# A change to a kernel

A Trainium2 kernel in Tile. Each change is traced through the code before it is run; then its result is given, and at the end why.

## The inputs

From the reference program:

~~~python
D_MODEL = 1024
BATCH = 1
SEQ = 256
DEPTH = 2
MLSTM_INNER = 2 * D_MODEL
MLSTM_HEADS = 4
MLSTM_HEAD_DIM = MLSTM_INNER // MLSTM_HEADS
MLSTM_CONV = 4
QKV_BLOCK = 4
MLSTM_CHUNK = 128
S5_GROUP = 16
S5_GROUPS = D_MODEL // S5_GROUP
S5_STATE = 64
S5_CHUNK = 128
DT_MIN = 0.001
DT_MAX = 0.1
D_FF = 2816
N_EXPERTS = 8
TOP_K = 2
N_EVEN = (DEPTH + 1) // 2
N_ODD = DEPTH // 2
DEEPNORM_ALPHA = (2 * DEPTH) ** 0.25
DEEPNORM_BETA = (8 * DEPTH) ** -0.25
LN_EPS = 1e-5
GRID_W = 64
CTX_LEN = 256
N_MIXERS = 3
EPS = 1e-6
ROPE_BASE = 10000.0
Q_BLOCK = 128
N_MOD = 6
MLA_HEADS = 8
MLA_NOPE = 128
MLA_ROPE = 64
MLA_V = 128
MLA_Q_RANK = 384
MLA_KV_RANK = 256
HG_HEADS = 8
HG_DK = D_MODEL // HG_HEADS
HG_DV = D_MODEL // HG_HEADS
HG_CHUNK = 64
DF_HEADS = 8
DF_DQK = D_MODEL // (2 * DF_HEADS)
DF_DV = 2 * DF_DQK
D_FF_2 = -(-(8 * D_MODEL) // (3 * 256)) * 256
N_MLA = (DEPTH + N_MIXERS - 1) // N_MIXERS
N_HG = (DEPTH + N_MIXERS - 2) // N_MIXERS
N_DF = DEPTH // N_MIXERS
def setup_inputs(seed=0):
    out = dict(first_inputs(seed))
    for name, value in second_inputs(seed + 1).items():
        if name != "x":
            out[name + "_2"] = value
    return out
def setup_inputs(seed=0):
    import zlib
    import numpy as np
    out = dict(_drawn_inputs(seed))
    spreads = {}
    factors = {'ada_b': 3.279,
     'ln_mix_g': 2.729,
     'ln_mix_b': 2.83,
     'ln_ffn_g': 2.924,
     'ln_ffn_b': 2.824,
     'mlstm_conv_b': 6.962,
     'mlstm_norm_w': 8.0,
     'mlstm_skip': 8.0,
     's5_lambda_re': 64.0,
     's5_lambda_im': 40.512,
     's5_b_re': 64.0,
     's5_b_im': 64.0,
     's5_c_re': 46.016,
     's5_c_im': 64.0,
     's5_log_dt': 55.424,
     's5_b_glu': 6.132,
     'norm1_w_2': 7.053,
     'norm2_w_2': 6.452,
     'mla_q_norm_w_2': 8.0,
     'mla_kv_norm_w_2': 8.0,
     'mla_qn_w_2': 8.0,
     'mla_qr_w_2': 8.0,
     'mla_kn_w_2': 8.0,
     'mla_kr_w_2': 8.0,
     'hg_o_norm_w_2': 27.082}
    for name, (base, spread) in spreads.items():
        noise = np.random.default_rng([zlib.crc32(name.encode()), seed]).standard_normal(out[name].shape)
        drawn = base * np.exp(spread * noise) if base else spread * noise
        out[name] = jnp.asarray(drawn.astype(out[name].dtype))
    for name, factor in factors.items():
        out[name] = (out[name] * factor).astype(out[name].dtype)
    return out
~~~

## The kernel

This version passes the check below. Parts that the changes do not touch are left out, as marked.

~~~python
import math
from contextlib import ExitStack
import numpy as np
import concourse.bass as bass
import concourse.tile as tile
from concourse import mybir
F32 = mybir.dt.float32
FR = mybir.dt.float32r
I32 = mybir.dt.int32
U32 = mybir.dt.uint32
AF = mybir.ActivationFunctionType
OP = mybir.AluOpType
AX = mybir.AxisListType
PSUM = bass.MemoryType.PSUM
P = 128
D = 1024
T = 256
NT = 2
KD = 8
FF = 2816
KF = 22
NE = 8
# ... lines 23 to 47 left out
        self.parts, self.at, self.n = [], {}, 0
# ... lines 49 to 53 left out
        self.at[name] = (self.n, f.shape[1], a.shape[0], a.shape[1:])
# ... lines 55 to 65 left out
def _c_mlstm(g):
# ... lines 67 to 82 left out
    oh = np.zeros((4, 4, P), f)
    for h in range(4):
        oh[h, h] = 1.0
# ... lines 86 to 209 left out
class Ring:
    def __init__(self, K, pre, raw, half, dma):
        self.K, self.pre, self.raw, self.half, self.dma = K, pre, raw, half, dma
        self.more, self.n = None, 0
    def load(self, src, shape):
        K = self.K
# ... lines 216 to 219 left out
                t = pool.tile([P] + list(shape), F32, name="raw2", tag="raw2", bufs=bufs)
# ... lines 221 to 225 left out
    def split(self, src, shape):
        K = self.K
        h = K.wp.tile([P] + list(shape), FR, name=self.pre + "wh", tag=self.pre + "wh", bufs=self.half)
        l = K.wp.tile([P] + list(shape), FR, name=self.pre + "wl", tag=self.pre + "wl", bufs=self.half)
        K.split(h, l, src)
        return h, l
class Kern:
    def __init__(self, tc, A, cats, ctx):
# ... lines 234 to 237 left out
        self.xp = ctx.enter_context(tc.tile_pool(name="xp", bufs=1))
        self.rp = ctx.enter_context(tc.tile_pool(name="rp", bufs=1))
        self.dp = ctx.enter_context(tc.tile_pool(name="dp", bufs=1, space=bass.MemoryType.DRAM))
        self.ps = ctx.enter_context(tc.tile_pool(name="ps", bufs=1, space=PSUM))
        self.ring = Ring(self, "", 3, 3, self.nc.sync)
# ... lines 243 to 247 left out
        self.C = self.load_cat("cst", self.cp, self.nc.sync)
# ... lines 249 to 259 left out
    def psum(self, name="mm", bufs=None):
        return self.ps.tile([P, 512], F32, name=name, tag="mm", bufs=self.n_ps)
    def split(self, h, l, src):
        self.nc.scalar.copy(h, src)
        self.nc.vector.tensor_sub(l, src, h.bitcast(F32))
# ... lines 265 to 270 left out
        V = self.nc.vector
        t = pool.tile([P, n], I32, name="rq_t", tag="rq_t", bufs=2)
        V.tensor_scalar(t, v.bitcast(I32), 1, None, op0=OP.logical_shift_right)
# ... lines 274 to 303 left out
    def flush(self):
        while self.later:
            self.tick()
# ... lines 307 to 319 left out
    def lin_xs(self, units, Xh, Xl, kt, nt, evac, n=512):
        ps = [self.psum() for _ in range(nt)]
        k = 0
        for src, per in units:
            raw = self.ring.load(src, [per, n])
            step = max(1, 1024 // n)
            for a in range(0, per, step):
                b = min(per, a + step)
                h, l = self.ring.split(raw[:, a:b], [b - a, n])
                for kk in range(b - a):
                    for t in range(nt):
                        ts = slice(t * P, (t + 1) * P)
# ... lines 332 to 337 left out
    def acc_xs(self, src, Xh, Xl, ps, first, last, per=4):
        raw = self.ring.load(src, [per, 512])
        for a in range(0, per, 2):
            h, l = self.ring.split(raw[:, a:a + 2], [2, 512])
            for kk in range(2):
                k = a + kk
                for t, p in enumerate(ps):
                    ts = slice(t * P, (t + 1) * P)
                    self.mm3(p, Xh[:, k, ts], Xl[:, k, ts], h[:, kk], l[:, kk], first and k == 0, last and k == per - 1)
        self.tick()
    def affine_T(self, srcs, G, B, dh, dl=None):
        nc = self.nc
        for kk in range(0, KD, 2):
            p = self.psum("tp")
            for j in range(2):
                for t in range(NT):
                    nc.tensor.transpose(p[:, j * T + t * P:j * T + (t + 1) * P],
                                        srcs[t][:, (kk + j) * P:(kk + j + 1) * P], self.C["ident"])
            self.affine_split(p, kk, G, B, dh, dl)
    def affine_split(self, p, kk, G, B, dh, dl=None, w=T):
# ... lines 358 to 386 left out
        self.mods, self.gates, self.ada_fin, self.ada_store = {}, {}, [], []
        self.ada_todo = [(l, ch, hf) for l in range(4) for ch in range(6) for hf in range(2)]
    def ada_pump(self, n):
        nc = self.nc
        for _ in range(min(n, len(self.ada_todo))):
# ... lines 392 to 401 left out
            acc = self.xp.tile([P, 512], F32, name="ada_acc", tag="ada_acc", bufs=2)
# ... lines 403 to 407 left out
    def ada_finish(self):
# ... lines 409 to 412 left out
        l, ch, hf, c0, w, acc = self.ada_fin.pop(0)
# ... lines 414 to 424 left out
        if hf == 0:
            self.gates[l, ch] = self.dp.tile([w, D], F32, name=f"gate{l}{ch}")
# ... lines 427 to 429 left out
        bt = self.xp.tile([2, 512], F32, name="ada_bt", tag="ada_bt", bufs=1)
# ... lines 431 to 449 left out
        V = self.nc.vector
# ... lines 451 to 462 left out
    def stats(self, n=2):
        return self.xp.tile([P, NT, n, 6], F32, name="st", tag="st", bufs=2)
# ... lines 465 to 471 left out
        V = nc.vector
# ... lines 473 to 480 left out
    def ln_affine(self, x, st, g, b):
        V, S, Po = self.nc.vector, self.nc.scalar, self.nc.gpsimd
# ... lines 483 to 489 left out
        own = [(0, halves[0]), (0, halves[1]), (1, halves[0])]
# ... lines 491 to 505 left out
    def xtile(self, name):
        return self.xp.tile([P, NT, D], F32, name=name, tag="x", bufs=2)
    def uT(self):
        h = self.xp.tile([P, KD, T], FR, name="uTh", tag="uTh", bufs=1)
        l = self.xp.tile([P, KD, T], FR, name="uTl", tag="uTl", bufs=1)
        return h, l
# ... lines 512 to 518 left out
    def mlstm(self, start, evac_out, before_out):
        nc, tc, A, C = self.nc, self.tc, self.A, self.C
        V, S, Te = nc.vector, nc.scalar, nc.tensor
        with ExitStack() as st:
            mp = st.enter_context(tc.tile_pool(name="ml", bufs=1))
# ... lines 524 to 531 left out
            def gate_maps():
                G = mp.tile([P, 32, 32], F32, name="G")
                V.memset(G, 0.0)
                for i, n in enumerate("qkv"):
                    wg = mp.tile([P, 16, 4, 8], F32, name="wg", tag="hn", bufs=2)
# ... lines 537 to 546 left out
            uh, ul = start()
            xm = mp.tile([P, 16, T], F32, name="xm")
            xc = mp.tile([P, 16, T], F32, name="xc")
            for u in range(8):
# ... lines 551 to 564 left out
                if u == 2:
                    G = gate_maps()
# ... lines 567 to 579 left out
            a, mx, on = ip, fp, e
# ... lines 581 to 595 left out
            for t in range(NT):
                ts = slice(t * P, (t + 1) * P)
# ... lines 598 to 601 left out
            acc = [[self.psum("acc") for _ in range(NT)] for _ in range(2)]
# ... lines 603 to 684 left out
            def turned(h):
# ... lines 686 to 688 left out
                for t in range(NT):
                    ts = slice(t * P, (t + 1) * P)
# ... lines 691 to 723 left out
    def swiglu(self, uh, ul, w13, w2, w2t, evac_out):
        nc, tc = self.nc, self.tc
        with ExitStack() as st:
            fp = st.enter_context(tc.tile_pool(name="ff", bufs=1))
            acc = [[self.psum("acc") for _ in range(NT)] for _ in range(2)]
# ... lines 729 to 756 left out
        V, S = nc.vector, nc.scalar
        k = cos
        V.tensor_scalar(k, ph, 1.0 / (2 * math.pi), 12582912.0, op0=OP.mult, op1=OP.add)
        V.tensor_scalar(k, k, 12582912.0, None, op0=OP.subtract)
# ... lines 761 to 764 left out
        S.activation(cos, cos, AF.Sin, bias=self.halfpi, scale=-1.0)
        S.activation(sin, ph, AF.Sin)
    def s5_prep(self, sp, tp):
        V, S = self.nc.vector, self.nc.scalar
        self.K5 = self.load_cat("cs5c", sp)
        K = self.load_cat("cs5", tp)
# ... lines 771 to 774 left out
        def t32(name):
            return tp.tile([P, 32], F32, name=name)
# ... lines 777 to 794 left out
        kk = tp.tile([P, 6, 32], F32, name="kk")
# ... lines 796 to 799 left out
        V.tensor_tensor(den, den, t0, op=OP.add)
# ... lines 801 to 803 left out
        V.tensor_tensor(t0, t0, t1, op=OP.add)
        V.tensor_tensor(kr, t0, den, op=OP.mult)
        V.tensor_tensor(t0, pi[:, 1], K["lr"], op=OP.mult)
        V.tensor_tensor(t1, am, K["li"], op=OP.mult)
        V.tensor_tensor(t0, t0, t1, op=OP.subtract)
        V.tensor_tensor(ki, t0, den, op=OP.mult)
# ... lines 810 to 819 left out
        V.tensor_scalar(th4, th, 4.0, None, op0=OP.mult)
# ... lines 821 to 825 left out
        tiles = {}
# ... lines 827 to 840 left out
    def s5_weights(self, i):
        nc, C, K, sp = self.nc, self.C, self.K5, self.sp
        V, S, Te = nc.vector, nc.scalar, nc.tensor
# ... lines 844 to 856 left out
        for g in range(2):
            q = slice(64 * g, 64 * g + 64)
            V.tensor_tensor(e["Cr"][q, :, :, g], m[0][q], m[1][q], op=OP.subtract)
            V.scalar_tensor_tensor(e["Ci"][q, :, :, g], m[2][q], -1.0, m[3][q], op0=OP.mult, op1=OP.subtract)
        Win = sp.tile([P, 2, 4, P], F32, name="Win", bufs=2)
        for c, nm in ((0, "Er"), (1, "Ei")):
            p = self.psum("Win")
            for j in range(4):
                Te.transpose(p[:, j * P:(j + 1) * P], e[nm][:, j].rearrange("p s g h -> p (s g h)"), C["ident"])
            nc.any.tensor_copy(Win[:, c], p.rearrange("p (j s) -> p j s", j=4))
        p = self.psum("L")
        for c, (el, er) in enumerate((("Er", "Cr"), ("Ei", "Ci"))):
            for j in range(4):
                for s in range(4):
                    w = P - 32 * s
                    Te.matmul(p[32 * s:32 * s + 32, j * P + 32 * s:(j + 1) * P],
# ... lines 873 to 875 left out
                              skip_group_check=True)
        pv = p.rearrange("p (j s) -> p j s", j=4)
        for s in range(4):
            q = slice(32 * s, 32 * s + 32)
            nc.any.tensor_copy(e["L"][q, :, 32 * s:], pv[q, :, 32 * s:])
        for j in range(4):
            V.scalar_tensor_tensor(e["L"][:, j], C["ident"], K["d4"][:, 4 * i + j:4 * i + j + 1], e["L"][:, j],
                                   op0=OP.mult, op1=OP.add)
        return e, Win
    def s5(self, n, G, B, after_u):
        nc, tc = self.nc, self.tc
        V, S, Te, Po = nc.vector, nc.scalar, nc.tensor, nc.gpsimd
        mg, pr, pi, qr, qi, bb, cs, sn = self.p5
        with ExitStack() as st:
            sp = self.s5c = st.enter_context(tc.tile_pool(name="s5", bufs=1))
            w5 = self.w5
            uT = self.xp.tile([P, KD, T], F32, name="u5T", tag="uTh", bufs=1)
            self.affine_T([n[:, t] for t in range(NT)], G, B, uT)
            U4 = sp.tile([P, 32, 64], F32, name="U4")
            uv = uT.rearrange("p i (c s) -> p i s c", s=4)
# ... lines 896 to 900 left out
            Y = uT.rearrange("p i (r c) -> p (i r) c", r=4)
            Zs, Xs = {}, {}
            def inputs(i):
                Win = w5[i][1]
                js = slice(4 * i, 4 * i + 4)
# ... lines 906 to 911 left out
                cb_ = cs[:, None, js].to_broadcast([P, 2, 4, 64])
                sb_ = sn[:, None, js].to_broadcast([P, 2, 4, 64])
# ... lines 914 to 918 left out
                Po.tensor_tensor(ta[:, 1], ta[:, 1], tb[:, 0], op=OP.subtract)
                Zs[i] = ta, cb_, sb_
            def states(i):
# ... lines 922 to 924 left out
                for c in range(2):
                    for j in range(4):
                        V.tensor_tensor_scan(z[:, c, j], mg[:, 4, 4 * i + j:4 * i + j + 1].to_broadcast([P, 64]), ta[:, c, j],
                                             0.0, op0=OP.mult, op1=OP.add)
                X = ta
                V.tensor_tensor(tb, z, sb_, op=OP.mult)
                V.tensor_tensor(z, z, cb_, op=OP.mult)
                Po.tensor_tensor(X[:, 0], z[:, 0], tb[:, 1], op=OP.subtract)
                Po.tensor_tensor(X[:, 1], z[:, 1], tb[:, 0], op=OP.add)
                Xs[i] = X
            inputs(0)
            for i in range(8):
                e = w5[i][0]
                js = slice(4 * i, 4 * i + 4)
# ... lines 939 to 943 left out
                for j in range(4):
                    Te.matmul(pY[:, j * 64:(j + 1) * 64], lhsT=e["L"][:, j], rhs=U4[:, 4 * i + j],
                              start=(j == 0), stop=False, skip_group_check=True)
                for c, er in enumerate(("Cr", "Ci")):
                    for j in range(4):
                        Te.matmul(pY[:, j * 64 + 1:(j + 1) * 64], lhsT=e[er][:, j, 1:5].rearrange("p m g h -> p (m g h)"),
                                  rhs=Xs[i][:, c, j, 0:63], start=False, stop=(c == 1), skip_group_check=True)
# ... lines 951 to 960 left out
            gh, gl = self.uT()
            for i in range(0, 8, 4):
                self.split(gh[:, i:i + 4], gl[:, i:i + 4], gT[:, i:i + 4])
        return gh, gl
    def glu(self, gh, gl, evac_out):
        nc, A = self.nc, self.A
        V, S = nc.vector, nc.scalar
# ... lines 968 to 972 left out
        for c in range(4):
            def ev(t, p, c=c):
                f = slice(256 * c, 256 * c + 256)
                sg = gp.tile([P, 256], F32, name="glu_g")
                V.tensor_tensor(sg, p[:, 256:], bg[:, f], op=OP.add)
                S.activation(sg, sg, AF.Sigmoid)
                vl = gp.tile([P, 256], F32, name="glu_v")
                V.tensor_tensor(vl, p[:, :256], bv[:, f], op=OP.add)
                V.tensor_tensor(vl, vl, sg, op=OP.mult)
                evac_out(t, f, vl)
            self.lin_xs([(A["glu"][c, kh], 4) for kh in range(2)], gh, gl, KD, NT, ev)
            self.ada_pump(1)
            if c < 2:
                self.side()
        st.close()
    def moe(self, n, G, B, after_u, acc, meanwhile, gate, st):
        nc, tc, A, C = self.nc, self.tc, self.A, self.C
        V, S, Te, Po = nc.vector, nc.scalar, nc.tensor, nc.gpsimd
# ... lines 991 to 1021 stand in the diff
            c1 = mp.tile(sq, F32, name="c1")
            c2 = mp.tile(sq, F32, name="c2")
            V.tensor_tensor(c2, a, b, op=OP.is_equal)
            V.tensor_tensor(c1, a, b, op=OP.is_gt)
            V.tensor_tensor(c2, c2, K["lower"][:, None].to_broadcast(sq), op=OP.mult)
            V.tensor_tensor(c1, c1, c2, op=OP.add)
            rk = mp.tile([P, NT, NE], F32, name="rk")
            V.reduce_sum(rk, c1, axis=AX.X)
            sel = mp.tile([P, NT, NE], F32, name="sel")
            V.tensor_scalar(sel, rk, 2.0, None, op0=OP.is_lt)
            self.side()
            p = self.psum("pos")
            Te.matmul(p[:, 0:8], lhsT=K["before"], rhs=sel[:, 0], start=True, stop=True)
            Te.matmul(p[:, 8:16], lhsT=C["ones"], rhs=sel[:, 0], start=True, stop=False)
            Te.matmul(p[:, 8:16], lhsT=K["before"], rhs=sel[:, 1], start=False, stop=True)
            Te.matmul(p[:, 16:24], lhsT=C["ones"], rhs=sel[:, 0], start=True, stop=False)
# ... lines 1038 to 1064 stand in the diff
                for t in range(NT):
                    for j in range(n):
                        e = e0 + j
                        V.tensor_scalar(oh[:, t, j], K["slot"], ps[:, t, e:e + 1], sel[:, t, e:e + 1],
                                        op0=OP.is_equal, op1=OP.mult)
                return oh
            def gather(oh, n, own):
                w = n * P
                xh, xl = own_x() if own else self.uT()
                for kk in range(0, KD, 2):
                    p = self.psum("gx")
                    for j in range(2):
                        k = kk + j
                        for t in range(NT):
                            for c, src in enumerate((th_, tl_)):
                                Te.matmul(p[:, j * T:j * T + w], lhsT=src[:, t, k * P:(k + 1) * P],
                                          rhs=oh[:, t, :n].rearrange("p a b -> p (a b)"),
                                          start=(t == 0 and c == 0), stop=(t == 1 and c == 1))
                    self.affine_split(p, kk, G, B, xh, xl, w)
                return xh, xl
            def routes(e, oh, j):
                o32 = oh[:, :, j].bitcast(F32)
                p = self.psum("ge")
                for t in range(NT):
                    Te.matmul(p[:, 0:NE], lhsT=o32[:, t], rhs=gt[:, t], start=(t == 0), stop=(t == 1))
                for t in range(NT):
                    Te.transpose(p[:, (1 + t) * P:(2 + t) * P], o32[:, t], C["ident"])
                ge = mp.tile([P, NE], F32, name="ge", tag="ge", bufs=4)
                V.tensor_copy(ge, p[:, :NE])
                ot = mp.tile([P, NT, P], FR, name="ot", tag="ot", bufs=4)
                nc.any.tensor_copy(ot, p[:, P:3 * P])
                return ge[:, e:e + 1], ot
            def output(ys, ge, ot, g=None):
# ... lines 1098 to 1104 stand in the diff
                    S.activation(yh[:, hf], ys[hf], AF.Copy, scale=ge)
                    V.scalar_tensor_tensor(yl[:, hf], ys[hf], ge, yh[:, hf].bitcast(F32), op0=OP.mult, op1=OP.subtract)
                def back():
                    for hf in range(2):
                        f = slice(512 * hf, 512 * hf + 512)
                        for t in range(NT):
                            q = self.psum("sc")
                            Te.matmul(q, lhsT=ot[:, t], rhs=yh[:, hf], start=True, stop=False)
                            Te.matmul(q, lhsT=ot[:, t], rhs=yl[:, hf], start=False, stop=True)
                            V.tensor_tensor(acc[:, t, f], acc[:, t, f], q, op=OP.add)
                            if g is not None:
                                V.bn_stats(st[:, t, hf], acc[:, t, f])
                self.defer(back)
            def expert(e, xh, xl, route, ahead, gf=None):
                ge, ot = route
                ys = []
                def down(g, hh, hl, per):
                    if g == 0:
                        ys.extend(self.psum("ys") for _ in range(2))
                    for hf in range(2):
                        src = A["m2"][e, hf, g] if per == 4 else A["m2t"][e, hf, 0]
                        self.acc_xs(src, hh, hl, ys[hf:hf + 1], g == 0, per < 4, per)
                    if per < 4:
                        output(ys, ge, ot, gf)
                for c in range(11):
                    g, i = c // 2, c % 2
                    if i == 0:
                        hh = mp.tile([P, 4, P], FR, name="mhh", tag="mhh", bufs=3)
                        hl = mp.tile([P, 4, P], FR, name="mhl", tag="mhl", bufs=3)
                    def ev(t, p, i=i, hh=hh, hl=hl):
                        sg = mp.tile([P, 256], F32, name="msg", tag="msg", bufs=2)
                        S.activation(sg, p[:, :256], AF.Silu)
                        V.tensor_tensor(sg, sg, p[:, 256:], op=OP.mult)
                        def turn():
                            q = self.psum("mT")
                            for a in range(2):
                                Te.transpose(q[:, a * P:(a + 1) * P], sg[:, a * P:(a + 1) * P], C["ident"])
                            self.split(hh[:, 2 * i:2 * i + 2], hl[:, 2 * i:2 * i + 2],
                                       q[:, :T].rearrange("p (a b) -> p a b", a=2))
                        self.defer(turn)
                    self.lin_xs([(A["m13"][e, c, kh], 4) for kh in range(2)], xh, xl, KD, 1, ev)
                    if i == 1 or c == 10:
# ... lines 1147 to 1175 stand in the diff
                gf = gate()
                def rest():
                    for t in range(NT):
                        S.mul(n[:, t], n[:, t], ALPHA)
                        for f in (slice(0, 512), slice(512, D)):
                            Po.tensor_tensor(acc[:, t, f], acc[:, t, f], gf[:, f], op=OP.mult)
                            Po.tensor_tensor(acc[:, t, f], acc[:, t, f], n[:, t, f], op=OP.add)
                expert(e, xh, xl, route[e], {4: rest}, gf)
            self.flush()
            self.ring.more = None
    def rms(self, ss, w, n, pool):
        v = pool.tile([P, w], F32, name="rm_v", tag="rm_v", bufs=2)
        self.nc.vector.tensor_scalar(v, ss, 1.0 / n, RMS_EPS, op0=OP.mult, op1=OP.add)
        return self.rsqrt(v, w, pool)
    def squares(self):
        return self.xp.tile([P, NT, 2], F32, name="sq2", tag="sq2", bufs=4)
    def square(self, ms, x, t, hf):
        s = slice(hf * 512, (hf + 1) * 512)
        self.nc.scalar.activation(self.junk(), x[:, t, s], AF.Square, scale=D ** -0.5, accum_out=ms[:, t, hf:hf + 1])
    def junk(self):
        return self.xp.tile([P, 512], F32, name="junk", tag="aft", bufs=2)
    def rms_rows(self, ys):
        nc = self.nc
        V, S = nc.vector, nc.scalar
        n = NT * len(ys)
        ms = self.xp.tile([P, 4], F32, name="ms", tag="ms", bufs=2)[:, :n]
# ... lines 1202 to 1208 left out
        z = self.rms(ms, n, 1.0, self.xp)
# ... lines 1210 to 1212 left out
    def rms_mod_T(self, *ys):
# ... lines 1214 to 1216 left out
        for (_, G, sh, uh, ul, _), u in zip(ys, us):
            self.affine_T(u, G, sh, uh, ul)
    def add_gated(self, x, gate, sq=None):
        nc = self.nc
        def ev(t, hf, p):
            s = slice(hf * 512, (hf + 1) * 512)
            tmp = self.xp.tile([P, 512], F32, name="gtd", tag="ada_acc", bufs=2)
# ... lines 1224 to 1229 left out
    def mla_tiles(self, pool, s):
        d = {n: pool.tile([P, k, T], FR, name=n + s) for n, k in (("qh", 3), ("ql", 3), ("kh", 2), ("kl", 2))}
# ... lines 1232 to 1235 left out
    def mla_in(self, xh, xl, d, rope):
        nc, A, C = self.nc, self.A, self.C
        V, S, Te = nc.vector, nc.scalar, nc.tensor
        pa = [self.psum("pa") for _ in range(NT)]
        pb = [self.psum("pb") for _ in range(NT)]
        for g in range(4):
            raw = self.ring.load(A["a_in"][g], [2, 704])
            for kk in range(2):
                h, l = self.ring.split(raw[:, kk], [704])
                kx = 2 * g + kk
                for t in range(NT):
                    ts = slice(t * P, (t + 1) * P)
                    self.mm3(pa[t][:, :384], xh[:, kx, ts], xl[:, kx, ts], h[:, :384], l[:, :384], kx == 0, kx == 7)
                    self.mm3(pb[t][:, :320], xh[:, kx, ts], xl[:, kx, ts], h[:, 384:], l[:, 384:], kx == 0, kx == 7)
# ... lines 1250 to 1253 left out
        wr = self.row("wr")[:, :768]
        nc.gpsimd.dma_start(wr, A["a_norm"])
        ss = self.xp.tile([P, NT, 3], F32, name="ss3", tag="ss3", bufs=2)
# ... lines 1257 to 1261 left out
        z = self.rms(ss.rearrange("p t i -> p (t i)"), 6, 1.0, self.xp)
        for t, cn in enumerate(cns):
            for i, (src, n, off) in enumerate(parts[t]):
                ro = 704 if i == 2 else off
                V.scalar_tensor_tensor(cn[:, off:off + n], src, z[:, 3 * t + i:3 * t + i + 1], wr[:, ro:ro + n],
                                       op0=OP.mult, op1=OP.mult)
        yield
        for t, cn in enumerate(cns):
            ts = slice(t * P, (t + 1) * P)
            p = self.psum("cT")
            for i in range(3):
                Te.transpose(p[:, i * P:(i + 1) * P], cn[:, i * P:(i + 1) * P], C["ident"])
            self.split(d["qh"][:, :, ts], d["ql"][:, :, ts], p[:, :384].rearrange("p (k t) -> p k t", k=3))
            p = self.psum("cT")
            for i in range(2):
                Te.transpose(p[:, i * P:(i + 1) * P], cn[:, 384 + i * P:384 + (i + 1) * P], C["ident"])
            self.split(d["kh"][:, :, ts], d["kl"][:, :, ts], p[:, :256].rearrange("p (k t) -> p k t", k=2))
            kr = cn[:, 640:704]
            kd = self.xp.tile([P, 2, 64], F32, name="kd", tag="kd", bufs=2)
            if rope:
                K = self.KA
# ... lines 1283 to 1289 left out
            Te.transpose(p[:, 384:512], kd.rearrange("p a b -> p (a b)"), C["ident"])
            nc.any.tensor_copy(d["krE"][0:64, ts], p[0:64, 384:512])
            nc.any.tensor_copy(d["krO"][64:128, ts], p[64:128, 384:512])
    def mla_stream(self, d, keys, pool, o, rope, proj):
        nc, A, C, K = self.nc, self.A, self.C, self.KA
        V, S, Te, Po = nc.vector, nc.scalar, nc.tensor, nc.gpsimd
        G = {}
        def product(slab, kt, w, sh, sl):
            raw = self.ring.load(slab, [kt, w])
            ps = [self.psum("u") for _ in range(NT)]
            for a in range(0, kt, 2):
                b = min(kt, a + 2)
                h, l = self.ring.split(raw[:, a:b], [b - a, w])
                for k in range(a, b):
                    for t in range(NT):
                        ts = slice(t * P, (t + 1) * P)
                        self.mm3(ps[t][:, :w], sh[:, k, ts], sl[:, k, ts], h[:, k - a], l[:, k - a], k == 0, k == kt - 1)
# ... lines 1307 to 1371 left out
        def scores(p, j):
# ... lines 1373 to 1380 left out
            for t in range(NT):
                ts = slice(t * P, (t + 1) * P)
# ... lines 1383 to 1395 left out
            def turn():
                pt = pool.tile([P, 4, T], F32, name="pt", tag="pt", bufs=2)
                for t in range(NT):
                    ts = slice(t * P, (t + 1) * P)
# ... lines 1400 to 1403 left out
                def out():
# ... lines 1405 to 1408 left out
                    oh, ol = o(h)
# ... lines 1410 to 1441 left out
    def mla_begin(self, ap):
# ... lines 1443 to 1455 left out
        own = lambda p: (knc[:, 2 * p:2 * p + 2], vc[:, :, T * p:T * p + T])
# ... lines 1457 to 1474 left out
    def mla_layer(self, x, ap):
        G, sh = self.gain(0, 0, 0)
        uh, ul = self.uT()
# ... lines 1478 to 1483 left out
        oh, ol = self.uT()
        kv = {}
        def own(p):
# ... lines 1487 to 1489 left out
        add = []
# ... lines 1491 to 1505 left out
    def ffn_both(self, ll, lc):
        nc, A = self.nc, self.A
        V, S = nc.vector, nc.scalar
        w13, w2, w2t = A["g130"], A["g20"], A["g2t0"]
        x, xc = ll[0], lc[0]
        with ExitStack() as st:
            fp = st.enter_context(self.tc.tile_pool(name="fb", bufs=1))
            xh = fp.tile([P, KD, 2 * T], FR, name="xbh")
            xl = fp.tile([P, KD, 2 * T], FR, name="xbl")
# ... lines 1515 to 1522 left out
            acc = fp.tile([P, 4, D], F32, name="acc")
            def down(g, hh, hl, per):
                for hf in range(2):
# ... lines 1526 to 1528 left out
                    for a in range(0, per, 2):
                        h, l = self.ring.split(raw[:, a:a + 2], [2, 512])
                        for k in range(a, a + 2):
                            for t, p in enumerate(ps):
                                ts = slice(t * P, (t + 1) * P)
                                self.mm3(p, hh[:, k, ts], hl[:, k, ts], h[:, k - a], l[:, k - a], k == 0, k == per - 1)
                    self.tick()
                    for t, p in enumerate(ps):
                        a, gt, y = acc[:, t, s], gs[t // 2][:, s], (xc, x)[t // 2][:, t % 2, s]
# ... lines 1538 to 1573 left out
        nc, K = self.nc, self.KH
        V, S = nc.vector, nc.scalar
# ... lines 1576 to 1579 left out
        S.activation(e, e, AF.Exp, scale=-1.0)
        V.tensor_scalar(r, e, 1.0, None, op0=OP.add)
        V.reciprocal(r, r)
        V.tensor_tensor(e, e, r, op=OP.mult)
        V.tensor_scalar(m, d, 0.0, None, op0=OP.is_gt)
        V.tensor_tensor(d, r, e, op=OP.subtract)
        V.tensor_tensor(m, m, d, op=OP.mult)
        V.tensor_tensor(lb, e, m, op=OP.add)
        V.tensor_tensor(om, r, m, op=OP.subtract)
        self.lb, self.om = lb, om
    def hg_gates(self, p, dr, g, k, f):
        V, S = self.nc.vector, self.nc.scalar
        S.activation(f, p, AF.Sigmoid)
        S.activation(k, p, AF.Sigmoid, scale=-1.0)
# ... lines 1594 to 1598 left out
    def hg_units(self, g, X, Xc, hp, G):
        nc, C, A = self.nc, self.C, self.A
        V, S, Te = nc.vector, nc.scalar, nc.tensor
        def two(name, bufs=2):
# ... lines 1603 to 1614 left out
        def values():
# ... lines 1616 to 1623 left out
            for p, (xh, xl) in zip(ps, (Xc, X)):
                for t in range(NT):
                    ts = slice(t * P, (t + 1) * P)
# ... lines 1627 to 1659 left out
                    St = G["S", dr] = hp.tile([P, 2, P], F32, name="St", tag=f"St{dr}", bufs=2)
# ... lines 1661 to 1684 left out
    def hg_group(self, g, hp, G, hTh, hTl):
        nc, C, K = self.nc, self.C, self.KH
        V, S, Te, Po = nc.vector, nc.scalar, nc.tensor, nc.gpsimd
        def two(name, bufs=1):
# ... lines 1689 to 1741 left out
        for t in range(NT):
            ts = slice(t * P, (t + 1) * P)
            for h in range(2):
# ... lines 1745 to 1747 left out
                Te.matmul(o, lhsT=Ff[:, h, ts], rhs=G["S", 0][:, h], start=False, stop=False)
                Te.matmul(o, lhsT=Fb[:, h, ts], rhs=G["S", 1][:, h], start=False, stop=True)
# ... lines 1750 to 1752 left out
        V.reduce_sum(s4, sq.rearrange("p (h d) -> p h d", h=4), axis=AX.X)
        z = self.rms(s4, 4, float(P), hp)
        on = hp.tile([P, 4, P], F32, name="on", tag="hon", bufs=1)
        V.tensor_tensor(on, p.rearrange("p (h d) -> p h d", h=4), z[:, :, None].to_broadcast([P, 4, P]), op=OP.mult)
        yield
        p = self.psum("oT")
        for i in range(4):
            Te.transpose(p[:, i * P:(i + 1) * P], on[:, i], C["ident"])
        ho = hp.tile([P, 2, T], F32, name="ho", tag="hsq", bufs=1)
        V.scalar_tensor_tensor(ho, p.rearrange("p (h t) -> p h t", h=2), K["onw"], sg, op0=OP.mult, op1=OP.mult)
        self.split(hTh, hTl, ho)
        yield
    def hg_layer(self, ll, lc):
# ... lines 1766 to 1768 left out
        with ExitStack() as st:
# ... lines 1770 to 1772 left out
            ch = hp.tile([P, KD, T], FR, name="cTh")
            cl = hp.tile([P, KD, T], FR, name="cTl")
            uh, ul = self.uT()
            x = ll[0]
            self.rms_mod_T((lc[0], Gc, shc, ch, cl, lc[1]), (x, Gl, shl, uh, ul, ll[1]))
# ... lines 1778 to 1783 left out
            for g in range(4):
                units += self.hg_units(g, (uh, ul), (ch, cl), hp, Gs[g])
# ... lines 1786 to 1788 left out
            def out(g, hh, hl, add=add):
                raw = self.ring.load(A["h_o"][g], [2, 2, 512])
                for hf in range(2):
                    h, l = self.ring.split(raw[:, hf], [2, 512])
                    ps = [self.psum() for _ in range(NT)]
                    for k in range(2):
                        for t, p in enumerate(ps):
                            ts = slice(t * P, (t + 1) * P)
                            self.mm3(p, hh[:, k, ts], hl[:, k, ts], h[:, k], l[:, k], k == 0, k == 1)
# ... lines 1798 to 1800 left out
            for g in range(4):
                hT = [hp.tile([P, 2, T], FR, name=n, tag=n, bufs=2) for n in ("hoh", "hol")]
# ... lines 1803 to 1809 left out
            self.flush()
            out(*last, add_last)
        G, sh = self.gain(1, 3, 0)
        gl = self.gate(3, 5)
        uh, ul = self.uT()
        self.rms_mod_T((x, G, sh, uh, ul, sq))
        self.swiglu(uh, ul, A["g131"], A["g21"], A["g2t1"], self.add_gated(x, gl))
    def run(self):
# ... lines 1818 to 1821 left out
        def start():
# ... lines 1823 to 1825 left out
            uh, ul = self.uT()
            self.affine_T([x[:, t] for t in range(NT)], sc, sh, uh, ul)
            return uh, ul
# ... lines 1829 to 1833 left out
        G, B = self.fold(0, 3, 0)
        lg, lb = self.row_load(A["lnr"][0, 0]), self.row_load(A["lnr"][0, 1])
        uh, ul = self.uT()
        self.affine_T([r[:, t] for t in range(NT)], G, B, uh, ul)
        self.affine(r, lg, lb)
# ... lines 1839 to 1842 left out
        sp = s5s.enter_context(self.tc.tile_pool(name="s5w", bufs=1))
        st = self.stats()
        with self.tc.tile_pool(name="s5t", bufs=1) as tp:
            self.swiglu(uh, ul, A["f13"], A["f2"], A["f2t"], lambda t, hf, p: self.resid(r2, x, t, hf, p, gf, st))
            self.ln_finish(r2, st)
            self.s5_prep(sp, tp)
        lg, lb = self.row_load(A["lnr"][0, 2]), self.row_load(A["lnr"][0, 3])
        G, B = self.fold(1, 0, 1)
# ... lines 1851 to 1857 left out
        st4 = self.xp.tile([P, NT, 4, 6], F32, name="st4")
        gh, gl = self.s5(x, G, B, lambda: self.affine(x, lg, lb))
# ... lines 1860 to 1863 left out
        def context():
            G, sh = self.gain(0, 0, 1)
            yield
            self.rms_rows([(H["x"], H["u"], None)])
            yield
            self.affine_T(H["u"], G, sh, *H["uT"])
            yield from self.mla_in(*H["uT"], self.mla_d[0], False)
        self.beside = context()
        with self.tc.tile_pool(name="ctx", bufs=1) as cp:
            H["x"] = cp.tile([P, NT, D], F32, name="ctx")
            H["u"] = [self.row("u") for _ in range(NT)]
            nc.scalar.dma_start(H["x"], A["ctx"].rearrange("(t p) d -> p t d", p=P))
            self.glu(gh, gl, evac)
            self.ln_finish(r, st4)
        G, B = self.fold(1, 3, 2)
        def keep():
# ... lines 1880 to 1885 stand in the diff
        ap = ms.enter_context(self.tc.tile_pool(name="mla", bufs=1))
        self.beside = self.mla_begin(ap)
        self.side(2)
        self.ln_affine(x, st, lg2, lb2)
        self.side()
        both = self.mla_layer(x, ap)
        ms.close()
        both = self.ffn_both(*both)
        self.hg_layer(*both)
        return x
def build(tc, A, cats, out):
    with ExitStack() as ctx:
        K = Kern(tc, A, cats, ctx)
        x = K.run()
        K.nc.sync.dma_start(out.rearrange("(t p) d -> p t d", p=P), x)
def kernel(**inputs):
# ... lines 1902 to 1905 left out
    A = {n: nc.dram_tensor(n, a.shape, F32, kind="ExternalInput").ap() for n, a in arrays.items()}
# ... lines 1907 to 1911 left out
~~~

## The check

Each version is built for the chip and then run in the instruction-level simulator with its race detector on. The run must end, and the outputs must be finite and agree with the reference within bounds. A version can fail by a data race, a semaphore race, a deadlock, NaN or inf, wrong values, a read of memory that it has not written, or a refusal by the build. The simulator fills memory that was never written with NaN and refuses most reads of bytes that still belong to an earlier tile. Tile gives a tile its slot at its first write; tiles of one tag take their slots in the order in which the code first writes them, while other ready work may be reordered; a deadlock over slots is found when the kernel is built.

## Change 1, to the kernel above

~~~diff
--- before.py
+++ after.py
@@ -991,31 +991,37 @@
         with ExitStack() as es:
             mp = es.enter_context(tc.tile_pool(name="moe", bufs=1))
             K = self.load_cat("cmoe", mp)
+            self.ring.more = mp, 2
             th_ = mp.tile([P, NT, D], FR, name="u_h")
             tl_ = mp.tile([P, NT, D], FR, name="u_l")
-            uh, ul = self.uT()
             def own_x():
                 return [mp.tile([P, KD, T], FR, name=n_, tag=n_, bufs=1) for n_ in ("xh", "xl")]
             meanwhile(*own_x())
+            wg = mp.tile([P, KD, NE], F32, name="wg")
+            V.tensor_tensor(wg, K["wr"], G[:, :, None].to_broadcast([P, KD, NE]), op=OP.mult)
+            p = self.psum("lg")
+            lg2 = p[:, :16].rearrange("p (t e) -> p t e", t=NT)
+            for k in range(KD):
+                Te.matmul(lg2, lhsT=B[:, k:k + 1].to_broadcast([P, P]),
+                          rhs=K["wr"][:, k, None].to_broadcast([P, NT, NE]), start=(k == 0), stop=False, skip_group_check=True)
             self.side()
-            self.affine_T([n[:, t] for t in range(NT)], G, B, uh, ul)
+            nT = self.xp.tile([P, KD, T], F32, name="nT", tag="uTh", bufs=1)
+            for kk in range(0, KD, 2):
+                q = self.psum("tp")
+                for j in range(2):
+                    for t in range(NT):
+                        Te.transpose(q[:, j * T + t * P:j * T + (t + 1) * P], n[:, t, (kk + j) * P:(kk + j + 1) * P], C["ident"])
+                nc.any.tensor_copy(nT[:, kk:kk + 2], q.rearrange("p (k t) -> p k t", k=2))
             self.side()
-            wr = mp.tile([P, KD, 2, NE], FR, name="wr")
-            self.split(wr[:, :, 0], wr[:, :, 1], K["wr"])
-            p = self.psum("lg")
             for k in range(KD):
                 for t in range(NT):
-                    ts = slice(t * P, (t + 1) * P)
-                    o = 24 * t
-                    Te.matmul(p[:, o:o + 16], lhsT=uh[:, k, ts], rhs=wr[:, k].rearrange("p a e -> p (a e)"),
-                              start=(k == t == 0), stop=(k == KD - 1), skip_group_check=True)
-                    Te.matmul(p[:, o + 16:o + 24], lhsT=ul[:, k, ts], rhs=wr[:, k, 0], start=False, stop=(k == KD - 1),
+                    Te.matmul(lg2[:, t], lhsT=nT[:, k, t * P:(t + 1) * P], rhs=wg[:, k], start=False, stop=(k == KD - 1),
                               skip_group_check=True)
             for t in range(NT):
                 self.split(th_[:, t], tl_[:, t], n[:, t])
             after_u()
             lg = mp.tile([P, NT, NE], F32, name="lg")
-            V.reduce_sum(lg, p[:, :48].rearrange("p (t c e) -> p t e c", t=NT, c=3), axis=AX.X)
+            V.tensor_copy(lg, lg2)
             sq = [P, NT, NE, NE]
             a = lg[:, :, None, :].to_broadcast(sq)
             b = lg[:, :, :, None].to_broadcast(sq)
@@ -1038,27 +1044,6 @@
             Te.matmul(p[:, 16:24], lhsT=C["ones"], rhs=sel[:, 1], start=False, stop=True)
             pos = mp.tile([P, 3, NE], F32, name="pos")
             V.tensor_copy(pos, p[:, :24])
-            mx = mp.tile([1, 8], F32, name="mxc")
-            V.reduce_max(mx[0:1, 0:1], pos[0:1, 2], axis=AX.X)
-            mxi = mp.tile([1, 1], I32, name="mxi")
-            V.tensor_copy(mxi, mx[0:1, 0:1])
-            is0 = mp.tile([P, 2, NT, NE], F32, name="is0")
-            V.tensor_scalar(is0[:, 0], rk, 0.0, None, op0=OP.is_equal)
-            V.tensor_scalar(is0[:, 1], rk, 1.0, None, op0=OP.is_equal)
-            x8 = mp.tile([P, 2, NT, NE], F32, name="x8")
-            for i in range(2):
-                V.tensor_tensor(x8[:, i], is0[:, i], lg, op=OP.mult)
-            tv = mp.tile([P, 4, NT], F32, name="tv")
-            V.reduce_sum(tv[:, 0:2], x8, axis=AX.X)
-            V.tensor_tensor(tv[:, 2], tv[:, 1], tv[:, 0], op=OP.subtract)
-            S.activation(tv[:, 2], tv[:, 2], AF.Exp)
-            V.tensor_scalar(tv[:, 3], tv[:, 2], 1.0, None, op0=OP.add)
-            V.reciprocal(tv[:, 0], tv[:, 3])
-            V.tensor_tensor(tv[:, 1], tv[:, 2], tv[:, 0], op=OP.mult)
-            gt = mp.tile([P, NT, NE], F32, name="gt")
-            for i in range(2):
-                V.tensor_tensor(x8[:, i], is0[:, i], tv[:, i, :, None].to_broadcast([P, NT, NE]), op=OP.mult)
-            V.tensor_tensor(gt, x8[:, 0], x8[:, 1], op=OP.add)
             def places(b, e0, n):
                 oh = mp.tile([P, NT, 2, P], FR, name="oh", tag="oh", bufs=1)
                 ps = pos if not b else pos1
@@ -1098,7 +1083,7 @@
                 yh, yl = (mp.tile([P, 2, 512], FR, name=n_, tag=n_, bufs=1) for n_ in ("yh", "yl"))
                 for hf in range(2):
                     if g is not None:
-                        y = mp.tile([P, 512], F32, name="yg", tag="oh", bufs=1)
+                        y = self.junk()
                         V.scalar_tensor_tensor(y, ys[hf], ge, g[:, 512 * hf:512 * hf + 512], op0=OP.mult, op1=OP.mult)
                         self.split(yh[:, hf], yl[:, hf], y)
                         continue
@@ -1147,29 +1132,57 @@
                         self.defer(lambda g=g, hh=hh, hl=hl, per=2 + 2 * i: down(g, hh, hl, per), 2)
                     if c in ahead:
                         ahead[c]()
-            V.memset(acc, 0.0)
-            pos1 = mp.tile([P, NT, NE], F32, name="pos1")
-            V.tensor_scalar(pos1, pos[:, :NT], -128.0, None, op0=OP.add)
-            over = nc.values_load(mxi[0:1, 0:1], min_val=0, max_val=T,
-                                  skip_runtime_bounds_check_because="a count of at most 256 tokens")
-            with tc.If(over > P):
-                for e in range(NE):
-                    oh = places(1, e, 1)
-                    xh, xl = gather(oh, 1, False)
-                    expert(e, xh[:, :, :P], xl[:, :, :P], routes(e, oh, 0), {})
-                    self.flush()
             pair, route = {}, {}
             def prepare(e):
                 oh = places(0, e, 2)
                 pair[e] = gather(oh, 2, e % 4 == 2)
+                if e == 0:
+                    gates()
                 for j in range(2):
                     route[e + j] = routes(e + j, oh, j)
+            gt = mp.tile([P, NT, NE], F32, name="gt")
+            def gates():
+                is0 = mp.tile([P, 2, NT, NE], F32, name="is0")
+                V.tensor_scalar(is0[:, 0], rk, 0.0, None, op0=OP.is_equal)
+                V.tensor_scalar(is0[:, 1], rk, 1.0, None, op0=OP.is_equal)
+                x8 = mp.tile([P, 2, NT, NE], F32, name="x8")
+                for i in range(2):
+                    V.tensor_tensor(x8[:, i], is0[:, i], lg, op=OP.mult)
+                tv = mp.tile([P, 4, NT], F32, name="tv")
+                V.reduce_sum(tv[:, 0:2], x8, axis=AX.X)
+                V.tensor_tensor(tv[:, 2], tv[:, 1], tv[:, 0], op=OP.subtract)
+                S.activation(tv[:, 2], tv[:, 2], AF.Exp)
+                V.tensor_scalar(tv[:, 3], tv[:, 2], 1.0, None, op0=OP.add)
+                V.reciprocal(tv[:, 0], tv[:, 3])
+                V.tensor_tensor(tv[:, 1], tv[:, 2], tv[:, 0], op=OP.mult)
+                for i in range(2):
+                    V.tensor_tensor(x8[:, i], is0[:, i], tv[:, i, :, None].to_broadcast([P, NT, NE]), op=OP.mult)
+                V.tensor_tensor(gt, x8[:, 0], x8[:, 1], op=OP.add)
             prepare(0)
+            pos1 = mp.tile([P, NT, NE], F32, name="pos1")
+            V.tensor_scalar(pos1, pos[:, :NT], -128.0, None, op0=OP.add)
+            mx = mp.tile([1, 8], F32, name="mxc")
+            V.reduce_max(mx[0:1, 0:1], pos[0:1, 2], axis=AX.X)
+            mxi = mp.tile([1, 1], I32, name="mxi")
+            V.tensor_copy(mxi, mx[0:1, 0:1])
+            def second():
+                over = nc.values_load(mxi[0:1, 0:1], min_val=0, max_val=T,
+                                      skip_runtime_bounds_check_because="a count of at most 256 tokens")
+                self.ring.more = None
+                with tc.If(over > P):
+                    for e in range(NE):
+                        oh = places(1, e, 1)
+                        xh, xl = gather(oh, 1, False)
+                        expert(e, xh[:, :, :P], xl[:, :, :P], routes(e, oh, 0), {})
+                        self.flush()
+                self.ring.more = mp, 2
             self.side(100)
-            self.ring.more = mp, 2
             for e in range(NE):
                 s = slice(e % 2 * P, e % 2 * P + P)
                 xh, xl = (a[:, :, s] for a in pair[e - e % 2])
+                if e == 3:
+                    self.flush()
+                    second()
                 if e + 1 < NE:
                     expert(e, xh, xl, route[e], {3: lambda: prepare(e + 1)} if e % 2 else {})
                     continue
@@ -1880,6 +1893,7 @@
             lg1, lb1 = self.row_load(A["lnr"][1, 0]), self.row_load(A["lnr"][1, 1])
             self.affine(r, lg1, lb1)
         x = self.xtile("acc")
+        self.nc.gpsimd.memset(x, 0.0)
         st = self.stats()
         self.moe(r, G, B, keep, x, lambda *uT: H.update(uT=uT), lambda: self.gate(1, 5), st)
         lg2, lb2 = self.row_load(A["lnr"][1, 2]), self.row_load(A["lnr"][1, 3])
~~~

### Trace

1. The diff, hunk by hunk.
- Hunk 1 (991): `self.ring.more = mp, 2` moves to the top; `uT()`/`affine_T`/`wr` go; new `wg`, a bias group into `lg2`, fp32 `nT` on tag `uTh`, fp32 router matmuls, `tensor_copy(lg, lg2)`. PSUM tag `mm`.
- Hunk 2 (1038): `mx`, `mxi` and the gate block removed.
- Hunk 3 (1098): `y` moves from tag `oh` to `junk()` (tag `aft`, bufs 2).
- Hunk 4 (1147): `V.memset(acc)` removed; `gates()` runs inside `prepare(0)`; the `tc.If` becomes `second()`, called at `e == 3`.
- Hunk 5 (1880): `gpsimd.memset(x, 0.0)` before `moe`.

2. Is the router still the same function? `affine_T` formed u = n·G + B with features on partitions (the body of `affine_split` is left out). Then u·wr = n·(G⊙wr) + B·wr. `wg[p,k,e] = wr[p,k,e]·G[p,k]`, shape [128,8,8]. The bias matmul has lhsT[p,m] = B[p,k] for all 128 m, so out[m,t,e] = Σp B[p,k]·wr[p,k,e], summed over k = 0..7. The algebra matches.

3. Are the accumulation flags right in bank `lg`? k=0 has `start=True`, clears the bank's bits and writes columns 0..15; k=1..7 add. The 16 later matmuls have `start=False` and add onto columns 0..7 (t=0) and 8..15 (t=1). The transposes between them go to tiles `q`, and two live PSUM tiles never share a bank, so no other `first_mm` clears these bits. The Trainium skill, "PSUM — Partial Sum Buffer", states that a matmul without `first_mm` adds where the bit is set, which is the case here.

4. Are the new operands legal? All are fp32 in SBUF with dim 0 on partitions and a zero step along the row; output is 16 fp32 columns in one bank. On a zero-step matmul operand the Trainium skill does not say. `nT[:, kk:kk+2]` receives [128,2,256] from a 512-column bank for kk = 0,2,4,6, so all 8 slabs are written before the router reads. `nT` is 8·256·4 = 8192 B, the size of tag `uTh`, which `u5T` also takes as F32. `lg` stays live over `side()` and four `tp` tiles; `n_ps` is left out.

5. Who writes `gt`, `pos1`, `mxi` and `acc` before their first read? `gates()` is called before `routes(0)` inside `prepare(0)`, and `gt` is bound before that call. `rk` and `lg` are written earlier. `pos1` and `mxi` are written after `prepare(0)` and first read in `second()`. `acc` is zeroed by the GpSimd memset (SBUF, legal), and its first read is `back()` of expert 0. Every first read has a writer.

6. Is hunk 3 safe? `y` is [128,512] F32, written and read at once by `split`, so each `aft` slot is freed within the same trip. The change shortens pressure on tag `oh`.

7. What is live on the bufs=1 tags when `second()` is traced? `gather(oh, 2, e % 4 == 2)` picks `uT()` for pairs 0 and 4 and `own_x()` for pairs 2 and 6.
- `prepare(0)`: pair 0 on `uTh`/`uTl`, read by experts 0 and 1.
- e=1, c=3: `prepare(2)`: pair 2 on `xh`/`xl`, read by experts 2 and 3.
- e=3, before the expert: `gather(oh, 1, False)` takes `uTh`/`uTl`, last read by expert 1, already traced and free.
- e=3, c=3: `prepare(4)` takes `uTh` after the `If`.
Pair 2 stays live over the `If` on a tag the block never touches. At e=2 or e=4 the result would differ for other reasons; at e=3 this suspicion closes on `False` in that call.

8. Do tags `ge` and `ot` (bufs 4) run out inside the `If`? Allocations so far are routes 0..3. Routes 0, 1, 2 are finished once their `output` and `back` are traced, which `self.flush()` before `second()` forces (`while self.later: self.tick()`). Route 3 stays live, holding one slot of each tag until expert 3. Inside the block eight routes follow, each consumed before the next by the inner `self.flush()`, so three free slots suffice. No instruction in the block needs route 3's slot specifically, since slots come from the free pool.

9. Do deferred closures cross the block edge? The outer flush empties `later`, so expert 2's `turn`, `down` and `back` are traced outside; the inner flush empties it after each trip, e=0 through e=7. No `ys`, `mhh`, `msg`, `yh` or `yl` tile is live at entry. `oh` of `prepare(2)` was last read by `routes(3)` during expert 1, so its single slot is free. All PSUM tiles are finished, and `self.side(100)` runs before the loop.

10. Does the inner `for e` disturb the outer one? It is local to `second`. The outer `xh, xl` were unpacked from the generator before the call and keep pair 2's columns 128..255. The lambda `prepare(e + 1)` reads `moe`'s `e` = 3, giving `prepare(4)`. In `places`, `ps = pos if not b else pos1` resolves `pos1` only when b=1.

11. Does the order of adds into `acc` hold? Overflow contributions now land after experts 0..2 and before 3..7, all as `acc + q`. `rest()` multiplies by `gf` only in expert 7, after the block, so the overflow part is gated as before. Only the rounding order changes. If the branch is skipped nothing outside reads a tile written inside it.

12. The ring. `more` is None inside the block, as it was when the old `If` ran, and is restored after. `more` is now set during the early `side()` calls, so their loads may draw `raw2` tiles from `mp`; `Ring.load` lines 216 to 225 are mostly left out. The tag existed in `mp` already with 2 bufs, and `side(100)` still runs with the pool open. A larger shape from a side load could raise the tag's size; the total cannot be formed. `wg` (256 B) replaces `wr` (512 B).

13. Removed waits. The kernel has no hand-written semaphores in these blocks; removing `affine_T` removes only tile dependencies. `keep()` rewrites `n` after the transposes and the `split` reads of `n` are traced, so the write is ordered behind them. `values_load` follows the write of `mxi` as before, only later.

14. Weighing. No certain fault follows from the printed lines. The riskiest new access is `gather(oh, 1, False)` inside the moved `If`, taking the single `uTh`/`uTl` slots mid-loop; it is closed by `e % 4 == 2`, which puts the live pair 2 on `own_x()`, and by `self.flush()` before `second()`. Remaining possibilities are a build refusal of the broadcast matmul operands or of space, and a slot deadlock at the block edge. The forecast is a pass.

Verdict before the run: it passes the check (chance of passing: 70 in 100).

### Result

The version deadlocked.

~~~text
DeadlockException: Deadlock detected!
Tile xc_22765 (needed by I-22766, InstDMACopy from kernel.py::1479) is waiting for a slot of tag 'x' of pool 'xp' (bufs=2); all of that tag's slots are held by acc_6330, r_4742.
Tile ada_bt_23647 (needed by I-23648, InstDMACopy from kernel.py::431) is waiting for a slot of tag 'ada_bt' (without tag= or offset=, a tile's tag is its name) of pool 'xp' (bufs=1); all of that tag's slots are held by ada_bt_23333.
Tile raw2_17183 (needed by I-17184, InstDMACopy from kernel.py::221) is waiting for a slot of tag 'raw2' (without tag= or offset=, a tile's tag is its name) of pool 'moe' (bufs=2); all of that tag's slots are held by raw2_17051, raw2_17084.
Tile ge_9552 (needed by I-9481, BassTileConditionalBlock from kernel.py::1172) is waiting for a slot of tag 'ge' (without tag= or offset=, a tile's tag is its name) of pool 'moe' (bufs=4); only 1 of that tag's slots is held (by ge_8001), but this control-flow block can't start until as many are free as its body uses.
If the tiles on a line above must be live at the same time, raise bufs= for their tag or give some of them another tag.
  line 1922, in kernel: with tile.TileContext(nc) as tc:
~~~

## Trying a fix

Step 8 clears this place wrongly by asking for "three free slots". The message says the block of line 1172 cannot start until as many `ge` slots are free as its body uses; `bufs` is 4 and `ge_8001` holds one. That tile is route 3, live until expert 3. `ot` has the same shape.

~~~diff
--- before.py
+++ after.py
@@ -1068,5 +1068,6 @@
                     self.affine_split(p, kk, G, B, xh, xl, w)
                 return xh, xl
-            def routes(e, oh, j):
+            def routes(e, oh, j, own=""):
+                bufs = 1 if own else 3
                 o32 = oh[:, :, j].bitcast(F32)
                 p = self.psum("ge")
@@ -1075,7 +1076,7 @@
                 for t in range(NT):
                     Te.transpose(p[:, (1 + t) * P:(2 + t) * P], o32[:, t], C["ident"])
-                ge = mp.tile([P, NE], F32, name="ge", tag="ge", bufs=4)
+                ge = mp.tile([P, NE], F32, name="ge", tag="ge" + own, bufs=bufs)
                 V.tensor_copy(ge, p[:, :NE])
-                ot = mp.tile([P, NT, P], FR, name="ot", tag="ot", bufs=4)
+                ot = mp.tile([P, NT, P], FR, name="ot", tag="ot" + own, bufs=bufs)
                 nc.any.tensor_copy(ot, p[:, P:3 * P])
                 return ge[:, e:e + 1], ot
@@ -1174,5 +1175,5 @@
                         oh = places(1, e, 1)
                         xh, xl = gather(oh, 1, False)
-                        expert(e, xh[:, :, :P], xl[:, :, :P], routes(e, oh, 0), {})
+                        expert(e, xh[:, :, :P], xl[:, :, :P], routes(e, oh, 0, "2"), {})
                         self.flush()
                 self.ring.more = mp, 2
~~~

The block now uses tags `ge2` and `ot2`, which nothing outside touches, so route 3 may stay live. Inside, `self.flush()` ends each route before the next, so one slot suffices. Outside, `prepare` at c = 3 makes three routes live at once, matching three slots, provided the previous expert's `back` is traced by then, which is likely. Each pair of tags still totals four slots, so space is unchanged. A block wait on another tag could still show. Chance of passing: 77 in 100.

The patched version passed the check.

The run confirms that separate tags let the block start and that three outside slots suffice; that `back` is traced in time rested on left-out lines. The patched version was not run on a chip. The patch cures the fault for the check and keeps the change whole. It gives up slots: outside, `ge` and `ot` have three instead of four, and the block's routes follow one another through one. The `ot` edits were not tested alone.

## Why change 1 failed

The deciding rule comes from the message: a control-flow block cannot start until as many slots of a tag are free as its body uses. The body calls `routes` eight times on a tag with `bufs=4`, and with three slots free it does not start, so it needs all four. The held slot is freed only by expert 3, which is traced after the block and whose tiles share tags such as `mhh` with the block's, so that they are first written after them: a cycle. Before the change the `If` ran before `prepare(0)`, with no `ge` or `ot` tile live.

On a chip. The build stops while the instructions are being ordered, so no program exists and nothing reaches a chip.

The trace in hindsight. Step 8 found the facts and closed on the wrong rule. From "Route 3 stays live, holding one slot of each tag until expert 3" it went on to "so three free slots suffice". It assumed that tiles inside a `tc.If` take slots one at a time, as in straight-line code. Step 7 applied the right test to pair 2 on `xh`/`xl`, "a tag the block never touches"; route 3 fails that test on `ge` and `ot`. Step 14 then ranked the `uTh` access as riskiest and left the slot deadlock as a remaining possibility. Step 7's remark that e=2 would differ is unsupported for `uTh` and `uTl`: pair 2 is on `own_x()` there too. Step 11's last sentence is too wide: `acc` is written inside the block by `back()` and read after it, which is harmless because it holds a value whether or not the branch runs.

To carry over. When a `tc.If` block is moved into the middle of a pipelined loop, list the tiles that are live across it and check that none shares a pool tag with the tiles the body allocates, unless enough slots are left over; the block must have its body's slots of that tag free at entry, however briefly each tile inside lives.
